# A change to a kernel

A Trainium2 kernel in Tile for eight cores. Each change is traced through the code before it is run; then its result is given, and at the end why.

## The inputs

From the reference program:

~~~python
D_MODEL = 1024
BATCH = 1
SEQ = 1024
DEPTH = 1
DEC_BATCH = 1
DEC_SEQ = 512
PAST_LEN = 128
N_META = 16
N_HEADS = 16
N_KV_HEADS = 4
HEAD_DIM = 64
GQA_GROUP = N_HEADS // N_KV_HEADS
ATTN_WIDTH = N_HEADS * HEAD_DIM
KV_WIDTH = N_KV_HEADS * HEAD_DIM
WINDOW = 128
BLOCK = 128
POOL_WINDOWS = (2, 4, 8, 16)
POOL_GROUPS = len(POOL_WINDOWS)
POOL_GROUP_WIDTH = 128
POOL_WIDTH = POOL_GROUPS * POOL_GROUP_WIDTH
N_BRANCHES = 2
IN_WIDTH = ATTN_WIDTH + 2 * KV_WIDTH + POOL_WIDTH + N_BRANCHES * D_MODEL
D_FF = 4 * D_MODEL
LN_EPS = 1e-5
DEEPNORM_ALPHA = float((2 * DEPTH) ** 0.25)
DEEPNORM_BETA = float((8 * DEPTH) ** -0.25)
kernel_name = "hybrid_swa_pool_deepnorm_encoder"
F32 = jnp.float32
_first_inputs = setup_float32
_narrow_inputs = setup_float32
~~~

The reference program's inputs, by name, type and shape, before any split over the cores:

~~~text
x_prompt: bfloat16 [1, 1024, 1024]
x_sample: bfloat16 [1, 512, 1024]
meta_tokens: bfloat16 [16, 1024]
ln_emb_g: bfloat16 [1024]
ln_emb_b: bfloat16 [1024]
w_in: bfloat16 [1, 1024, 4096]
sink: bfloat16 [1, 16]
w_pool: bfloat16 [1, 4, 128, 128]
pool_scale: bfloat16 [1, 512]
w_bo_attn: bfloat16 [1, 1024, 1024]
w_bo_pool: bfloat16 [1, 512, 1024]
w_out: bfloat16 [1, 1024, 1024]
ln1_g: bfloat16 [1, 1024]
ln1_b: bfloat16 [1, 1024]
w_mlp1: bfloat16 [1, 1024, 4096]
b_mlp1: bfloat16 [1, 4096]
w_mlp2: bfloat16 [1, 4096, 1024]
b_mlp2: bfloat16 [1, 1024]
ln2_g: bfloat16 [1, 1024]
ln2_b: bfloat16 [1, 1024]
~~~

## The kernel

This version passes the check below. Parts that the changes do not touch are left out, as marked.

~~~python
import numpy as np
import ml_dtypes
from concourse import mybir
import concourse.bass as bass
from concourse.libnrt import PhysicalAddress, get_dma_mask_from_physical, logical_to_physical_core_id
from concourse.tile import collective_barrier_group_sizes
from concourse.masks import make_identity
BF = mybir.dt.bfloat16
F32 = mybir.dt.float32
ALU = mybir.AluOpType
ACT = mybir.ActivationFunctionType
AX = mybir.AxisListType
NC = 8
ALPHA = float(2.0 ** 0.25)
EPS = 1e-5
GROUPS = [list(range(8))]
BIG = 1e30
def input_shard_spec():
    return {}
def _tables():
    rel = np.zeros((NC, 128, 736), np.float32)
    q = np.arange(128)
# ... lines 23 to 62 left out
def kernel(tc, ins, outs):
    nc = tc.nc
    V, S, G, T = nc.vector, nc.scalar, nc.gpsimd, nc.tensor
    rel_np, slope_np, band_np, inv_np = _tables()
    rel_d = nc.inline_tensor(rel_np, "rel_tab")
    slope_d = nc.inline_tensor(slope_np, "slope_tab")
    band_d = nc.inline_tensor(band_np, "band_tab")
    inv_d = nc.inline_tensor(inv_np, "inv_tab")
    pid = nc.partition_id()
    lo_n = (pid + 7) % 8
    hi_n = (pid + 1) % 8
    def after(inst, prev):
        tc.add_manual_dep(inst.ins, prev.ins.name, mybir.DependencyInfo(mybir.DependencyClass.Sync, mybir.DependencyReason.DATA), reason="order")
    def places(arm):
        root = arm.logical - arm.logical % 8
        phys = [logical_to_physical_core_id(root + i, arm.node_id_4, trn_type="TRN2") for i in range(8)]
        return arm.logical % 8, phys, lambda a, b: get_dma_mask_from_physical(phys[a], phys[b])
    from contextlib import ExitStack
    with ExitStack() as st:
        cst = st.enter_context(tc.sbuf_pool(name="cst", bufs=1))
        wp = st.enter_context(tc.sbuf_pool(name="wp", bufs=1))
        ph = ExitStack()
        p1 = ph.enter_context(tc.sbuf_pool(name="p1", bufs=1))
        wk = ph.enter_context(tc.sbuf_pool(name="wk", bufs=2))
        ps = st.enter_context(tc.psum_pool(name="ps", bufs=1))
        def mm_tile(name="mm"):
            return ps.tile([128, 512], F32, name=name, tag="mm", bufs=3)
        def s_tile(name="sp"):
            return ps.tile([128, 512], F32, name=name, tag="s", bufs=2)
        def t_tile(name="tp"):
            return ps.tile([128, 1024], BF, name=name, tag="pt", bufs=2)
        xa = p1.tile([128, 1024], BF, name="xa")
        xb = p1.tile([128, 1024], BF, name="xb")
        xp, xs, mt = ins["x_prompt"], ins["x_sample"], ins["meta_tokens"]
        vec = cst.tile([68, 128], BF, name="vec")
        vrow = {}
        r0 = 0
        for nm, nr in (("ln_emb_g", 8), ("ln_emb_b", 8), ("ln1_g", 8), ("ln1_b", 8), ("pool_scale", 4), ("b_mlp1", 32)):
            vrow[nm] = (r0, nr)
            r0 += nr
        def ld_vec(eng, nm):
            r, n = vrow[nm]
            src = ins[nm][:] if nm.startswith("ln_emb") else ins[nm][0]
            eng.dma_start(out=vec[r:r + n, :], in_=src.rearrange("(r c) -> r c", c=128))
        win = ins["w_in"][0].rearrange("(k p) c -> p k c", p=128)
        def wbig(i):
            return wp.tile([128, 4096], BF, name=f"wb{i}", tag="wb", bufs=12)
        def ld_in(n, c0):
            t = wbig(n)[:].rearrange("p (k c) -> p k c", k=8)
            return t, nc.sync.dma_start(out=t, in_=win[:, :, c0:c0 + 512])
        wkv = wbig(0)[:].rearrange("p (k c) -> p k c", k=8)
        nc.sync.dma_start(out=xb[64:80, :], in_=mt[:, :])
        ld_vec(G, "ln_emb_g")
        ld_vec(G, "ln_emb_b")
        S.dma_start(out=xa[:], in_=xp[0, bass.ds(pid * 128, 128), :])
        S.dma_start(out=xb[0:64, :], in_=xs[0, bass.ds(pid * 64, 64), :])
        nc.sync.dma_start(out=xb[80:88, :], in_=xp[0, bass.ds(lo_n * 128 + 120, 8), :])
        nc.sync.dma_start(out=xb[88:96, :], in_=xp[0, bass.ds(hi_n * 128, 8), :])
        nc.sync.dma_start(out=xb[96:104, :], in_=xs[0, bass.ds(lo_n * 64 + 56, 8), :])
        nc.sync.dma_start(out=xb[104:112, :], in_=xs[0, bass.ds(hi_n * 64, 8), :])
        S.dma_start(out=wkv[:, :, 0:256], in_=win[:, :, 1024:1280])
        S.dma_start(out=wkv[:, :, 256:512], in_=win[:, :, 1280:1536])
        ident = cst.tile([128, 128], BF, name="ident")
        make_identity(nc, ident[:])
        ones = cst.tile([128, 128], BF, name="ones")
        G.memset(ones[:], 1.0)
        epsc = cst.tile([128, 3], F32, name="epsc")
        V.memset(epsc[:, 0:1], EPS)
        V.memset(epsc[:, 1:2], EPS / (ALPHA * ALPHA))
        V.memset(epsc[:, 2:3], -0.5)
        rel = p1.tile([128, 736], BF, name="rel")
        S.dma_start(out=rel[:], in_=rel_d[bass.ds(pid, 1), :, :].squeeze(0))
        slp = cst.tile([128, 8], F32, name="slp")
        G.dma_start(out=slp[:], in_=slope_d[:, :])
        snk16 = cst.tile([128, 16], BF, name="snk16")
        G.dma_start(out=snk16[:], in_=ins["sink"][0].partition_broadcast(128))
        wq0, _ = ld_in(1, 0)
        wu, d_wu = ld_in(2, 1536)
        band = p1.tile([128, 2, 4, 192], BF, name="band")
        inv = p1.tile([128, 4, 192], F32, name="inv")
        wpool = wp.tile([128, 4, 128], BF, name="wpool")
        wq1, d_wq1 = ld_in(3, 512)
        nsnk = cst.tile([128, 24], F32, name="nsnk")
        V.tensor_scalar_mul(nsnk[:, 0:16], snk16[:], -1.0)
        sv = snk16[:].rearrange("p (q e) -> p e q", e=2)
        for e in range(2):
            V.tensor_scalar_mul(nsnk[e * 64:(e + 1) * 64, 16:24], sv[e * 64:(e + 1) * 64, e, :], -1.0)
        def stats(x, n, tag):
            stt = cst.tile([128, 2, 6], F32, name="stt", tag=tag + "st", bufs=2)
            for h in range(2):
                V.bn_stats(stt[:n, h, :], x[:n, h * 512:(h + 1) * 512])
            mv = cst.tile([128, 2], F32, name="mv", tag=tag + "mv", bufs=2)
            V.bn_aggr(mv[:n], stt[:n])
            return mv
        def rstd(mv, n, eps_col, tag):
            rs = cst.tile([128, 2], F32, name="rs", tag=tag + "rs", bufs=2)
            S.activation(rs[:n, 0:1], mv[:n, 1:2], ACT.Sqrt, bias=epsc[:n, eps_col:eps_col + 1])
            V.reciprocal(rs[:n, 1:2], rs[:n, 0:1])
            return rs
        xT = cst.tile([128, 8, 240], BF, name="xT")
        xh = [wk.tile([128, 1024], BF, name="xh") for _ in range(2)]
        mva = stats(xa, 128, "e")
        rsa = rstd(mva, 128, 0, "e")
        nba = cst.tile([128, 1], F32, name="nba")
        V.scalar_tensor_tensor(nba[:], mva[:, 0:1], -1.0, rsa[:, 1:2], op0=ALU.mult, op1=ALU.mult)
        S.activation(xh[0][:], xa[:], ACT.Identity, bias=nba[:, 0:1], scale=rsa[:, 1:2])
        mvb = stats(xb, 112, "e")
        rsb = rstd(mvb, 112, 0, "e")
        V.tensor_scalar(xh[1][:112], xb[:112], mvb[:112, 0:1], rsb[:112, 1:2], op0=ALU.subtract, op1=ALU.mult)
        vps = t_tile("vps")
        T.transpose(vps[:, 0:16], vec[0:16, :], ident[0:16, 0:16])
        vc = cst.tile([128, 68], F32, name="vc")
        V.tensor_copy(vc[:, 0:16], vps[:, 0:16])
        embg, embb, l1g, l1b, psc, b1c = (vc[:, a:b] for a, b in ((0, 8), (8, 16), (16, 24), (24, 32), (32, 36), (36, 68)))
        for k in range(8):
            tp = t_tile() if k % 2 else ps.tile([128, 1024], BF, name="tps", tag="s", bufs=2)
            T.transpose(tp[:, 0:128], xh[0][:, k * 128:(k + 1) * 128], ident[:])
            T.transpose(tp[:, 128:240], xh[1][:112, k * 128:(k + 1) * 128], ident[:112, :112])
            if k % 2:
                S.activation(xT[:, k, :], tp[:, 0:240], ACT.Identity, bias=embb[:, k:k + 1], scale=embg[:, k:k + 1])
            else:
                V.tensor_scalar(xT[:, k, :], tp[:, 0:240], embg[:, k:k + 1], embb[:, k:k + 1], op0=ALU.mult, op1=ALU.add)
        R = p1.tile([128, 5, 640], BF, name="R")
        KM = p1.tile([128, 2, 16], BF, name="KM")
        VB = p1.tile([128, 3, 256], BF, name="VB")
        G.memset(VB[64:128, 2, :], 0.0)
        left = collective_barrier_group_sizes(8, nc.trn_type)
        tok = p1.tile([128, 1], F32, name="tok")
        G.memset(tok[:], 0.0)
        xch = ExitStack()
        cc = xch.enter_context(tc.collective(replica_groups=GROUPS, shared_outs=[R[:], VB[:]], sems=1 + len(left)))
        for p in range(2):
            acc = mm_tile()
            for k in range(8):
                T.matmul(acc[:, 0:208], lhsT=wkv[:, k, p * 128:(p + 1) * 128], rhs=xT[:, k, 0:208], start=(k == 0), stop=(k == 7))
            V.tensor_copy(R[:, 2, p * 128:(p + 1) * 128], acc[:, 0:128])
            S.copy(R[:, 2, 512 + p * 64:512 + (p + 1) * 64], acc[:, 128:192])
            S.copy(KM[:, p, :], acc[:, 192:208])
        acc = mm_tile()
        for k in range(8):
            T.matmul(acc[:, 0:256], lhsT=xT[:, k, 0:128], rhs=wkv[:, k, 256:512], start=(k == 0), stop=(k == 7))
        V.tensor_copy(R[:, 2, 256:512], acc[:, 0:256])
        acc = mm_tile()
        for k in range(8):
            T.matmul(acc[0:80, 0:256], lhsT=xT[:, k, 128:208], rhs=wkv[:, k, 256:512], start=(k == 0), stop=(k == 7))
        S.copy(VB[0:64, 1, :], acc[0:64, 0:256])
        V.tensor_copy(VB[64:80, 2, :], acc[64:80, 0:256])
        for arm in tc.SwitchCoreId([mybir.EngineType.Pool], n=256):
            me, phys, mask = places(arm)
            total = 0
            for d in (-1, 1, -2, 2):
                src = (me - d) % 8
                total += (2 if abs(d) == 2 else 2) * bin(mask(src, me)).count("1")
            for d in (1, -1, 2, -2):
                to = (me + d) % 8
                pa = PhysicalAddress.from_phys(phys[to], node_id=arm.node_id_4)
                s = 2 - d
                kw = dict(remote_sem=cc.sems[0], pid=pa.pnc, routing_id=pa.rid, dma_engine_mask=mask(me, to))
                c = 0 if abs(d) == 1 else 512
                cc.remote_dma(R[:, s, c:640], R[:, 2, c:640], **kw)
                h = 64 * (s % 2)
                cc.remote_dma(VB[h:h + 64, s // 2, :], VB[0:64, 1, :], **kw)
            cc.wait_inc(cc.sems[0], total, acquire=[R[:], VB[:]])
        units = []
        for p in range(2):
            for isb in (False, True):
                for a in range(2):
                    for i in range(2 if isb else 4):
                        units.append((p, isb, a, i))
        tts = {}
        def gen_bias(n):
            p, isb, a, i = units[n]
            j = 2 * p + a
            t = p1.tile([128, 404], F32, name="tt", tag="tt", bufs=10)
            if isb:
                G.tensor_scalar(t[:, 0:336], rel[:, 400:736], slp[:, 2 * j + i:2 * j + i + 1], 1.0, op0=ALU.mult, op1=ALU.mult)
                c = 16 + 2 * j + i
                G.tensor_copy(t[:, 336:337], nsnk[:, c:c + 1])
            else:
                G.tensor_scalar(t[:, 0:400], rel[:, 0:400], 2.0 ** (-(4 * j + i + 1) / 2.0), 1.0, op0=ALU.mult, op1=ALU.mult)
                c = 4 * j + i
                G.tensor_copy(t[:, 400:401], nsnk[:, c:c + 1])
            tts[n] = t
        qT = p1.tile([128, 8, 192], BF, name="qT")
        ev = 0
        def qtile(p, i):
            w = (wq0, wq1)[p]
            acc = mm_tile()
            for k in range(8):
                for a in range(2):
                    T.matmul(acc[a * 64:(a + 1) * 64, 0:192], lhsT=w[:, k, a * 256 + i * 64:a * 256 + (i + 1) * 64], rhs=xT[:, k, 0:192], start=(k == 0), stop=(k == 7))
            if i % 2:
                return S.mul(qT[:, 4 * p + i, :], acc[:, 0:192], -0.125)
            return V.tensor_scalar_mul(qT[:, 4 * p + i, :], acc[:, 0:192], -0.125)
# ... lines 257 to 261 left out
        after(nc.sync.dma_start(out=wpool[:], in_=ins["w_pool"][0].rearrange("g c d -> c g d")), q0)
        vec2 = cst.tile([52, 128], BF, name="vec2")
# ... lines 264 to 286 left out
        for i in range(8):
# ... lines 288 to 290 left out
            if i == 0:
                for n, nm in enumerate(("ln1_g", "ln1_b", "ln2_g", "ln2_b", "b_mlp2")):
                    b = cst.tile([128, 1024], BF, name=f"bc{n}")
                    after(nc.sync.dma_start(out=b[:], in_=ins[nm][0].partition_broadcast(128)), q0)
                    bc.append(b)
        w2v = ins["w_mlp2"][0].rearrange("(k p) c -> p k c", p=128)
        w2 = []
        for i in range(8):
            tv = wbig(8 + i)[:].rearrange("p (k c) -> p k c", k=4)
            nc.sync.dma_start(out=tv, in_=w2v[:, 4 * i:4 * i + 4, :])
            w2.append(tv)
        for n in range(10):
            gen_bias(n)
        for i in range(1, 4):
            qtile(0, i)
        u1 = p1.tile([128, 512], BF, name="u1")
        u2 = p1.tile([128, 512], BF, name="u2")
        for ut, o, n in ((u1, 0, 128), (u2, 128, 112)):
            acc = mm_tile()
            for k in range(8):
                T.matmul(acc[0:n, :], lhsT=xT[:, k, o:o + n], rhs=wu[:, k, :], start=(k == 0), stop=(k == 7))
            S.copy(ut[0:n, :], acc[0:n, :])
        vps2 = t_tile("vps2")
        T.transpose(vps2[:, 0:52], vec2[:, :], ident[0:52, 0:52])
        V.tensor_copy(vc[:, 16:68], vps2[:, 0:52])
        dT = p1.tile([128, 4, 192], BF, name="dT")
# ... lines 317 to 321 left out
        yp = p1.tile([128, 4, 192], BF, name="yp")
        def ypool(g):
            acc = mm_tile()
            T.matmul(acc[:, 0:192], lhsT=wpool[:, g, :], rhs=dT[:, g, :], start=True, stop=True)
            V.tensor_scalar(yp[:, g, :], acc[:, 0:192], psc[:, g:g + 1], None, op0=ALU.mult)
# ... lines 327 to 329 left out
        tg = cst.tile([128, 16, 192], BF, name="tg")
        mB = cst.tile([128, 8, 192], BF, name="mB")
        mT = cst.tile([128, 8, 192], BF, name="mT")
        tanhs = []
        def gate(n):
            acc = mm_tile()
            w = wg[((n // 4) + 2) % 4]
            for k in range(8):
                T.matmul(acc[:, 0:192], lhsT=w[:, k, (n % 4) * 128:(n % 4 + 1) * 128], rhs=xT[:, k, 0:192], start=(k == 0), stop=(k == 7))
            tanhs.append(S.activation(tg[:, n, :], acc[:, 0:192], ACT.Tanh, scale=0.5))
        def bpool(f):
            acc = mm_tile()
            for k in range(4):
                T.matmul(acc[:, 0:192], lhsT=wbp[:, k, f * 128:(f + 1) * 128], rhs=yp[:, k, :], start=(k == 0), stop=(k == 3))
            V.scalar_tensor_tensor(mB[:, f, :], tg[:, 8 + f, :], 1.0, acc[:, 0:192], op0=ALU.add, op1=ALU.mult)
        fillers = [(gate, 8 + n) for n in range(8)] + [(gate, n) for n in range(8)] + [(bpool, f) for f in range(8)]
        def fill(n):
            for _ in range(n):
                if fillers:
                    f, arg = fillers.pop(0)
                    f(arg)
        oT = cst.tile([128, 8, 192], BF, name="oT")
        ptb = [p1.tile([128, 2, 404], BF, name=f"ptb{n}") for n in range(2)]
        for t in ptb:
            G.memset(t[:, :, 336:404], 0.0)
        nptb = 0
        steps = [units[i:i + 2] for i in range(0, 24, 2)]
        state = {}
        PTs = {}
        def scores(s):
            nonlocal nptb
            p, isb, a, i0 = steps[s][0]
            r = slice(a * 64, (a + 1) * 64)
            L = 336 if isb else 400
            if isb:
                Pt = ptb[nptb % 2]
                nptb += 1
            else:
                Pt = wk.tile([128, 2, 404], BF, name="Pt", bufs=4)
            mn = wk.tile([128, 2], F32, name="mn", bufs=4)
            ls = wk.tile([128, 2], F32, name="ls", bufs=4)
            for e in range(2):
                n = 2 * s + e
                i = i0 + e
                sp = s_tile()
                if isb:
                    for h in range(2):
                        T.matmul(sp[h * 64:(h + 1) * 64, 0:320], lhsT=qT[r, 4 * p + 2 * i + h, 128:192], rhs=R[r, :, 512 + p * 64:512 + (p + 1) * 64], start=True, stop=True)
                        T.matmul(sp[h * 64:(h + 1) * 64, 320:336], lhsT=qT[r, 4 * p + 2 * i + h, 128:192], rhs=KM[r, p, :], start=True, stop=True)
                    c = 16 + 2 * (2 * p + a) + i
                else:
                    T.matmul(sp[:, 0:384], lhsT=qT[r, 4 * p + i, 0:128], rhs=R[r, 1:4, p * 128:(p + 1) * 128], start=True, stop=True)
                    T.matmul(sp[:, 384:400], lhsT=qT[r, 4 * p + i, 0:128], rhs=KM[r, p, :], start=True, stop=True)
                    c = 4 * (2 * p + a) + i
                t = tts[n]
                V.tensor_tensor_reduce(out=t[:, 0:L], in0=sp[:, 0:L], in1=t[:, 0:L], scale=1.0, scalar=nsnk[:, c:c + 1], op0=ALU.add, op1=ALU.min, accum_out=mn[:, e:e + 1])
                S.activation(Pt[:, e, 0:L + 1], t[:, 0:L + 1], ACT.Exp, bias=mn[:, e:e + 1], scale=-1.0, accum_out=ls[:, e:e + 1])
                if n + 10 < 24:
                    gen_bias(n + 10)
            state[s] = (Pt, ls)
        def norm(s):
            p, isb, a, i0 = steps[s][0]
            Pt, ls = state[s]
            L = 336 if isb else 400
            rl = wk.tile([128, 2], F32, name="rl", bufs=4)
            V.reciprocal(rl[:], ls[:])
            for e in range(2):
                V.tensor_scalar(Pt[:, e, 0:L], Pt[:, e, 0:L], rl[:, e:e + 1], None, op0=ALU.mult)
        def trans(s):
            p, isb, a, i0 = steps[s][0]
            Pt, ls = state[s]
            key = (p, isb, a)
            if key not in PTs:
                PTs[key] = wk.tile([128, 3, 256], BF, name="PTb", bufs=2) if isb else wk.tile([128, 4, 512], BF, name="PT", bufs=3)
            PT = PTs[key]
            tp = t_tile("tpp")
            for e in range(2):
                for c in range(3):
                    T.transpose(tp[:, c * 256 + e * 128:c * 256 + (e + 1) * 128], Pt[:, e, c * 128:(c + 1) * 128], ident[:])
                if not isb:
                    T.transpose(tp[64:80, 768 + e * 128:768 + (e + 1) * 128], Pt[:, e, 384:400], ident[:])
            q = i0 * 128
            src = tp[:, 0:768].rearrange("p (c q) -> p c q", c=3)
            if s % 3 == 2:
                S.copy(PT[:, 0:3, q:q + 256], src)
            else:
                V.tensor_copy(PT[:, 0:3, q:q + 256], src)
            if not isb:
                if s % 3 == 2:
                    V.tensor_copy(PT[64:80, 3, q:q + 256], tp[64:80, 768:1024])
                else:
                    S.copy(PT[64:80, 3, q:q + 256], tp[64:80, 768:1024])
        def pv(p, isb):
            ob = ps.tile([128, 512], F32, name="ob", tag="o", bufs=1)
            w = 256 if isb else 512
            for c in range(3):
                for a in range(2):
                    j = 2 * p + a
                    T.matmul(ob[a * 64:(a + 1) * 64, 0:w], lhsT=VB[:, c, j * 64:(j + 1) * 64] if isb else R[:, 1 + c, 256 + j * 64:256 + (j + 1) * 64], rhs=PTs[(p, isb, a)][:, c, 0:w], start=(c == 0), stop=(isb and c == 2))
            if not isb:
                for a in range(2):
                    j = 2 * p + a
                    T.matmul(ob[a * 64:(a + 1) * 64, 0:512], lhsT=VB[64:80, 2, j * 64:(j + 1) * 64], rhs=PTs[(p, isb, a)][64:80, 3, :], start=False, stop=True)
            if isb:
                V.tensor_copy(oT[:, 4 * p:4 * p + 4, 128:192], ob[:, 0:256].rearrange("p (i q) -> p i q", i=4))
            else:
                V.tensor_copy(oT[:, 4 * p:4 * p + 4, 0:128], ob[:, 0:512].rearrange("p (i q) -> p i q", i=4))
        last_step = {}
        for s, (u0, u1_) in enumerate(steps):
            last_step[s] = (u0[0], u0[1]) if s == len(steps) - 1 or steps[s + 1][0][:2] != u0[:2] else None
        for s in range(len(steps) + 3):
            if s < len(steps):
                scores(s)
            if 0 <= s - 1 < len(steps):
                norm(s - 1)
            fill(1)
            if 0 <= s - 2 < len(steps):
                trans(s - 2)
            fill(1)
            if 0 <= s - 3 and last_step[s - 3]:
                pv(*last_step[s - 3])
        fill(99)
        signalled = 0
        for n, size in enumerate(left):
            if n:
                cc.wait_inc(cc.sems[n], signalled, acquire=[tok[:]])
            sig = cc.remote_sem_update_broadcast(cc.sems[1 + n], replica_group_size=size, release=[tok[:]]).ins
            signalled = sig.remote_sem_inc()
        cc.wait_inc(cc.sems[len(left)], signalled, acquire=[tok[:]])
        xch.close()
        for f in range(8):
            acc = mm_tile()
            for k in range(8):
                T.matmul(acc[:, 0:192], lhsT=wba[k // 4][:, k % 4, f * 128:(f + 1) * 128], rhs=oT[:, k, :], start=(k == 0), stop=(k == 7))
            t = wk.tile([128, 192], BF, name="t1")
            V.scalar_tensor_tensor(t[:], tg[:, f, :], 1.0, acc[:, 0:192], op0=ALU.add, op1=ALU.mult)
            V.tensor_tensor(mT[:, f, :], t[:], mB[:, f, :], op=ALU.add)
        scr = cst.tile([128, 1], F32, name="scr")
        after(S.activation(scr[:], epsc[:, 0:1], ACT.Sqrt), tanhs[-1])
        ph.close()
        p2 = st.enter_context(tc.sbuf_pool(name="p2", bufs=1, reuse_waits="tile"))
        wk2 = st.enter_context(tc.sbuf_pool(name="wk2", bufs=3, reuse_waits="tile"))
        yT = p2.tile([128, 8, 192], BF, name="yT")
        yg = p2.tile([128, 8, 194], BF, name="yg")
        sq = p2.tile([128, 8, 192], BF, name="sq")
        V.tensor_copy(yg[:, :, 192:193], l1g.unsqueeze(2))
        V.tensor_copy(yg[:, :, 193:194], l1b.unsqueeze(2))
        smp = ps.tile([128, 512], F32, name="smp", tag="s", bufs=2)
        sqp = ps.tile([128, 512], F32, name="sqp", tag="s", bufs=2)
        def stat(k):
            T.matmul(smp[:, 0:192], lhsT=ones[:], rhs=yT[:, k, :], start=(k == 0), stop=(k == 7))
            T.matmul(sqp[:, 0:192], lhsT=ones[:], rhs=sq[:, k, :], start=(k == 0), stop=(k == 7))
# ... lines 482 to 490 left out
        mu = p2.tile([128, 192], F32, name="mu")
        nrsf = p2.tile([128, 192], F32, name="nrsf")
        hT = p2.tile([128, 32, 192], BF, name="hT")
        def up_mm(f):
            m = f % 6
            acc = mm_tile() if m < 3 else ps.tile([128, 512], F32, name="mo", tag="o", bufs=1) if m == 3 else ps.tile([128, 512], F32, name="mp", tag="pt", bufs=2)
            for k in range(8):
                T.matmul(acc[:, 0:194], lhsT=w1[f // 4][:, k, (f % 4) * 128:(f % 4 + 1) * 128], rhs=yg[:, k, :], start=(k == 0), stop=(k == 7))
            return acc
        def up_ev(f, acc):
            cz = wk2.tile([128, 2], F32, name="cz")
            V.tensor_copy(cz[:], acc[:, 192:194])
            V.tensor_tensor(cz[:, 1:2], cz[:, 1:2], b1c[:, f:f + 1], op=ALU.add)
            t = wk2.tile([128, 192], F32, name="tz")
            V.scalar_tensor_tensor(t[:], mu[:], cz[:, 0:1], acc[:, 0:192], op0=ALU.mult, op1=ALU.subtract)
            t2 = wk2.tile([128, 192], F32, name="tz2")
            G.tensor_tensor(t2[:], t[:], nrsf[:], op=ALU.mult)
            t3 = wk2.tile([128, 192], BF, name="tz3")
            S.activation(t3[:], t2[:], ACT.Relu, bias=cz[:, 1:2])
            S.activation(hT[:, f, :], t3[:], ACT.Square)
# ... lines 511 to 513 left out
        mu2 = p2.tile([128, 192], F32, name="mu2")
        var = p2.tile([128, 192], F32, name="var")
        sd1 = p2.tile([128, 192], F32, name="sd1")
# ... lines 517 to 526 left out
        up_ev(31, accs[31])
        def res_rows(n0, n, reps):
            tp = t_tile("ty")
            for h in range(reps):
                for k in range(8):
                    T.transpose(tp[h * 64:h * 64 + n, k * 128:(k + 1) * 128], yT[:, k, n0:n0 + n], ident[:])
            return tp
# ... lines 534 to 539 left out
        bA = p2.tile([128, 1024], BF, name="bA")
        V.scalar_tensor_tensor(bA[:], bc[1][:], ALPHA, bc[4][:], op0=ALU.mult, op1=ALU.add)
        resA = p2.tile([128, 1024], F32, name="resA")
# ... lines 543 to 547 left out
        resB = p2.tile([128, 512], F32, name="resB")
        gB = p2.tile([128, 512], BF, name="gB")
        oB = p2.tile([128, 512], BF, name="oB")
        bB = p2.tile([128, 512], BF, name="bB")
# ... lines 552 to 561 left out
        pair = p2.tile([128, 2, 128], F32, name="pair")
# ... lines 563 to 566 left out
        y2 = p2.tile([128, 1024], F32, name="y2")
        zA = p2.tile([128, 1024], BF, name="zA")
        zB = p2.tile([128, 512], BF, name="zB")
        yB = p2.tile([128, 512], F32, name="yB")
        evA = [p2.tile([128, 7, 512], BF, name=f"evA{h}") for h in range(2)]
        evB = [p2.tile([128, 7, 256], BF, name=f"evB{h}") for h in range(2)]
# ... lines 573 to 576 left out
        with tc.collective(replica_groups=GROUPS, shared_outs=[t[:] for t in evA + evB], sems=4) as cc:
            def gather(evs, z, sems, first):
                w = z[:].shape[1] // 2
                for arm in tc.SwitchCoreId([mybir.EngineType.Pool], n=256):
                    me, phys, mask = places(arm)
                    if me == 0:
                        if first:
                            cc.wait_entry_barrier(synchronizes=[t[:] for t in evA + evB])
                        for ev, sem in zip(evs, sems):
                            cc.wait_inc(sem, sum(bin(mask(i, 0)).count("1") for i in range(1, 8)), acquire=[ev[:]])
                    else:
                        pa = PhysicalAddress.from_phys(phys[0], node_id=arm.node_id_4)
# ... lines 589 to 604 left out
            stB = p2.tile([128, 6], F32, name="stB")
            V.bn_stats(stB[:], yB[:])
            mvB = p2.tile([128, 2], F32, name="mvB")
# ... lines 608 to 611 left out
            ms = p2.tile([128, 6], F32, name="ms")
# ... lines 613 to 631 left out
~~~

## The check

Each version is built for the chip and then run in the instruction-level simulator with its race detector on. The run must end, and the outputs must be finite and agree with the reference within bounds. A version can fail by a data race, a semaphore race, a deadlock, NaN or inf, wrong values, a read of memory that it has not written, or a refusal by the build. The simulator fills memory that was never written with NaN and refuses most reads of bytes that still belong to an earlier tile. Tile gives a tile its slot at its first write; tiles of one tag take their slots in the order in which the code first writes them, while other ready work may be reordered; a deadlock over slots is found when the kernel is built.

## Change 1, to the kernel above

~~~diff
--- before.py
+++ after.py
@@ -91,8 +91,24 @@
             return ps.tile([128, 512], F32, name=name, tag="s", bufs=2)
         def t_tile(name="tp"):
             return ps.tile([128, 1024], BF, name=name, tag="pt", bufs=2)
+        R = p1.tile([128, 5, 640], BF, name="R")
+        KM = p1.tile([128, 2, 16], BF, name="KM")
+        VB = p1.tile([128, 3, 256], BF, name="VB")
+        left = collective_barrier_group_sizes(8, nc.trn_type)
+        tok = p1.tile([128, 1], F32, name="tok")
+        G.memset(tok[:], 0.0)
+        G.memset(VB[64:128, 2, :], 0.0)
+        xch = ExitStack()
+        cc = xch.enter_context(tc.collective(replica_groups=GROUPS, shared_outs=[R[:], VB[:]], sems=2 + len(left)))
+        epsc = cst.tile([128, 3], F32, name="epsc")
+        V.memset(epsc[:, 0:1], EPS)
+        V.memset(epsc[:, 1:2], EPS / (ALPHA * ALPHA))
+        V.memset(epsc[:, 2:3], -0.5)
+        scr = cst.tile([128, 2], F32, name="scr")
+        S.activation(scr[:, 0:1], epsc[:, 0:1], ACT.Sqrt)
         xa = p1.tile([128, 1024], BF, name="xa")
         xb = p1.tile([128, 1024], BF, name="xb")
+        xc = p1.tile([32, 1024], BF, name="xc")
         xp, xs, mt = ins["x_prompt"], ins["x_sample"], ins["meta_tokens"]
         vec = cst.tile([68, 128], BF, name="vec")
         vrow = {}
@@ -111,31 +127,27 @@
             t = wbig(n)[:].rearrange("p (k c) -> p k c", k=8)
             return t, nc.sync.dma_start(out=t, in_=win[:, :, c0:c0 + 512])
         wkv = wbig(0)[:].rearrange("p (k c) -> p k c", k=8)
-        nc.sync.dma_start(out=xb[64:80, :], in_=mt[:, :])
+        G.dma_start(out=xb[64:80, :], in_=mt[:, :])
         ld_vec(G, "ln_emb_g")
         ld_vec(G, "ln_emb_b")
-        S.dma_start(out=xa[:], in_=xp[0, bass.ds(pid * 128, 128), :])
-        S.dma_start(out=xb[0:64, :], in_=xs[0, bass.ds(pid * 64, 64), :])
-        nc.sync.dma_start(out=xb[80:88, :], in_=xp[0, bass.ds(lo_n * 128 + 120, 8), :])
-        nc.sync.dma_start(out=xb[88:96, :], in_=xp[0, bass.ds(hi_n * 128, 8), :])
-        nc.sync.dma_start(out=xb[96:104, :], in_=xs[0, bass.ds(lo_n * 64 + 56, 8), :])
-        nc.sync.dma_start(out=xb[104:112, :], in_=xs[0, bass.ds(hi_n * 64, 8), :])
-        S.dma_start(out=wkv[:, :, 0:256], in_=win[:, :, 1024:1280])
-        S.dma_start(out=wkv[:, :, 256:512], in_=win[:, :, 1280:1536])
+        nc.sync.dma_start(out=xa[:], in_=xp[0, bass.ds(pid * 128, 128), :])
+        nc.sync.dma_start(out=xb[0:64, :], in_=xs[0, bass.ds(pid * 64, 64), :])
+        nc.sync.dma_start(out=wkv[:, :, 0:256], in_=win[:, :, 1024:1280])
+        nc.sync.dma_start(out=wkv[:, :, 256:512], in_=win[:, :, 1280:1536])
         ident = cst.tile([128, 128], BF, name="ident")
         make_identity(nc, ident[:])
         ones = cst.tile([128, 128], BF, name="ones")
         G.memset(ones[:], 1.0)
-        epsc = cst.tile([128, 3], F32, name="epsc")
-        V.memset(epsc[:, 0:1], EPS)
-        V.memset(epsc[:, 1:2], EPS / (ALPHA * ALPHA))
-        V.memset(epsc[:, 2:3], -0.5)
         rel = p1.tile([128, 736], BF, name="rel")
         S.dma_start(out=rel[:], in_=rel_d[bass.ds(pid, 1), :, :].squeeze(0))
         slp = cst.tile([128, 8], F32, name="slp")
-        G.dma_start(out=slp[:], in_=slope_d[:, :])
+        S.dma_start(out=slp[:], in_=slope_d[:, :])
         snk16 = cst.tile([128, 16], BF, name="snk16")
-        G.dma_start(out=snk16[:], in_=ins["sink"][0].partition_broadcast(128))
+        S.dma_start(out=snk16[:], in_=ins["sink"][0].partition_broadcast(128))
+        G.dma_start(out=xc[0:8, :], in_=xp[0, bass.ds(lo_n * 128 + 120, 8), :])
+        G.dma_start(out=xc[8:16, :], in_=xp[0, bass.ds(hi_n * 128, 8), :])
+        G.dma_start(out=xc[16:24, :], in_=xs[0, bass.ds(lo_n * 64 + 56, 8), :])
+        G.dma_start(out=xc[24:32, :], in_=xs[0, bass.ds(hi_n * 64, 8), :])
         wq0, _ = ld_in(1, 0)
         wu, d_wu = ld_in(2, 1536)
         band = p1.tile([128, 2, 4, 192], BF, name="band")
@@ -160,15 +172,13 @@
             V.reciprocal(rs[:n, 1:2], rs[:n, 0:1])
             return rs
         xT = cst.tile([128, 8, 240], BF, name="xT")
-        xh = [wk.tile([128, 1024], BF, name="xh") for _ in range(2)]
+        xh = [wk.tile([128, 1024], BF, name="xh", bufs=3) for _ in range(3)]
         mva = stats(xa, 128, "e")
         rsa = rstd(mva, 128, 0, "e")
-        nba = cst.tile([128, 1], F32, name="nba")
-        V.scalar_tensor_tensor(nba[:], mva[:, 0:1], -1.0, rsa[:, 1:2], op0=ALU.mult, op1=ALU.mult)
-        S.activation(xh[0][:], xa[:], ACT.Identity, bias=nba[:, 0:1], scale=rsa[:, 1:2])
-        mvb = stats(xb, 112, "e")
-        rsb = rstd(mvb, 112, 0, "e")
-        V.tensor_scalar(xh[1][:112], xb[:112], mvb[:112, 0:1], rsb[:112, 1:2], op0=ALU.subtract, op1=ALU.mult)
+        V.tensor_scalar(xh[0][:], xa[:], mva[:, 0:1], rsa[:, 1:2], op0=ALU.subtract, op1=ALU.mult)
+        mvb = stats(xb, 80, "e")
+        rsb = rstd(mvb, 80, 0, "e")
+        V.tensor_scalar(xh[1][:80], xb[:80], mvb[:80, 0:1], rsb[:80, 1:2], op0=ALU.subtract, op1=ALU.mult)
         vps = t_tile("vps")
         T.transpose(vps[:, 0:16], vec[0:16, :], ident[0:16, 0:16])
         vc = cst.tile([128, 68], F32, name="vc")
@@ -177,20 +187,11 @@
         for k in range(8):
             tp = t_tile() if k % 2 else ps.tile([128, 1024], BF, name="tps", tag="s", bufs=2)
             T.transpose(tp[:, 0:128], xh[0][:, k * 128:(k + 1) * 128], ident[:])
-            T.transpose(tp[:, 128:240], xh[1][:112, k * 128:(k + 1) * 128], ident[:112, :112])
+            T.transpose(tp[:, 128:208], xh[1][:80, k * 128:(k + 1) * 128], ident[:80, :80])
             if k % 2:
-                S.activation(xT[:, k, :], tp[:, 0:240], ACT.Identity, bias=embb[:, k:k + 1], scale=embg[:, k:k + 1])
+                S.activation(xT[:, k, 0:208], tp[:, 0:208], ACT.Identity, bias=embb[:, k:k + 1], scale=embg[:, k:k + 1])
             else:
-                V.tensor_scalar(xT[:, k, :], tp[:, 0:240], embg[:, k:k + 1], embb[:, k:k + 1], op0=ALU.mult, op1=ALU.add)
-        R = p1.tile([128, 5, 640], BF, name="R")
-        KM = p1.tile([128, 2, 16], BF, name="KM")
-        VB = p1.tile([128, 3, 256], BF, name="VB")
-        G.memset(VB[64:128, 2, :], 0.0)
-        left = collective_barrier_group_sizes(8, nc.trn_type)
-        tok = p1.tile([128, 1], F32, name="tok")
-        G.memset(tok[:], 0.0)
-        xch = ExitStack()
-        cc = xch.enter_context(tc.collective(replica_groups=GROUPS, shared_outs=[R[:], VB[:]], sems=1 + len(left)))
+                V.tensor_scalar(xT[:, k, 0:208], tp[:, 0:208], embg[:, k:k + 1], embb[:, k:k + 1], op0=ALU.mult, op1=ALU.add)
         for p in range(2):
             acc = mm_tile()
             for k in range(8):
@@ -200,40 +201,59 @@
             S.copy(KM[:, p, :], acc[:, 192:208])
         acc = mm_tile()
         for k in range(8):
-            T.matmul(acc[:, 0:256], lhsT=xT[:, k, 0:128], rhs=wkv[:, k, 256:512], start=(k == 0), stop=(k == 7))
-        V.tensor_copy(R[:, 2, 256:512], acc[:, 0:256])
-        acc = mm_tile()
-        for k in range(8):
             T.matmul(acc[0:80, 0:256], lhsT=xT[:, k, 128:208], rhs=wkv[:, k, 256:512], start=(k == 0), stop=(k == 7))
         S.copy(VB[0:64, 1, :], acc[0:64, 0:256])
         V.tensor_copy(VB[64:80, 2, :], acc[64:80, 0:256])
+        acc = mm_tile()
+        for k in range(8):
+            T.matmul(acc[:, 0:256], lhsT=xT[:, k, 0:128], rhs=wkv[:, k, 256:512], start=(k == 0), stop=(k == 7))
+        V.tensor_copy(R[:, 2, 256:512], acc[:, 0:256])
         for arm in tc.SwitchCoreId([mybir.EngineType.Pool], n=256):
             me, phys, mask = places(arm)
-            total = 0
-            for d in (-1, 1, -2, 2):
-                src = (me - d) % 8
-                total += (2 if abs(d) == 2 else 2) * bin(mask(src, me)).count("1")
-            for d in (1, -1, 2, -2):
+            got = sum(2 * bin(mask((me - d) % 8, me)).count("1") for d in (-1, 1, -2, 2))
+            sent = sum(2 * bin(mask(me, (me + d) % 8)).count("1") for d in (-1, 1, -2, 2))
+            def send(d, dst, src):
                 to = (me + d) % 8
                 pa = PhysicalAddress.from_phys(phys[to], node_id=arm.node_id_4)
+                cc.remote_dma(dst, src, remote_sem=cc.sems[0], local_sem=cc.sems[1], pid=pa.pnc, routing_id=pa.rid, dma_engine_mask=mask(me, to))
+            for d in (1, -1, 2, -2):
                 s = 2 - d
-                kw = dict(remote_sem=cc.sems[0], pid=pa.pnc, routing_id=pa.rid, dma_engine_mask=mask(me, to))
-                c = 0 if abs(d) == 1 else 512
-                cc.remote_dma(R[:, s, c:640], R[:, 2, c:640], **kw)
                 h = 64 * (s % 2)
-                cc.remote_dma(VB[h:h + 64, s // 2, :], VB[0:64, 1, :], **kw)
-            cc.wait_inc(cc.sems[0], total, acquire=[R[:], VB[:]])
+                send(d, VB[h:h + 64, s // 2, :], VB[0:64, 1, :])
+            for d in (2, -2):
+                send(d, R[:, 2 - d, 512:640], R[:, 2, 512:640])
+            for d in (1, -1):
+                send(d, R[:, 2 - d, :], R[:, 2, :])
+            cc.wait_inc(cc.sems[0], got, acquire=[R[:], VB[:]])
+            cc.wait_inc(cc.sems[1], sent, acquire_for_writing=[R[:], VB[:]], block_collective=True)
+        mvc = stats(xc, 32, "e")
+        rsc = rstd(mvc, 32, 0, "e")
+        V.tensor_scalar(xh[2][:32], xc[:], mvc[:32, 0:1], rsc[:32, 1:2], op0=ALU.subtract, op1=ALU.mult)
+        tpc = t_tile("tpc")
+        for k in range(8):
+            T.transpose(tpc[:, k * 32:(k + 1) * 32], xh[2][:32, k * 128:(k + 1) * 128], ident[:32, :32])
+        hx = wk.tile([128, 8, 32], F32, name="hx", bufs=1)
+        V.tensor_tensor(hx[:], tpc[:, 0:256].rearrange("p (k c) -> p k c", k=8), embg.unsqueeze(2).broadcast_to([128, 8, 32]), op=ALU.mult)
+        V.tensor_tensor(xT[:, :, 208:240], hx[:], embb.unsqueeze(2).broadcast_to([128, 8, 32]), op=ALU.add)
+        sel = p1.tile([128, 128], BF, name="sel")
+        G.memset(sel[:], 0.0)
+        for i in range(4):
+            G.tensor_copy(sel[64:80, 32 * i:32 * i + 16], ident[64:80, 64:80])
+        VM = p1.tile([128, 256], BF, name="VM")
+        acc = mm_tile()
+        T.matmul(acc[:, 0:256], lhsT=sel[64:80, :], rhs=VB[64:80, 2, :], start=True, stop=True)
+        V.tensor_copy(VM[:], acc[:, 0:256])
         units = []
         for p in range(2):
             for isb in (False, True):
-                for a in range(2):
-                    for i in range(2 if isb else 4):
+                for i in range(2 if isb else 4):
+                    for a in range(2):
                         units.append((p, isb, a, i))
         tts = {}
         def gen_bias(n):
             p, isb, a, i = units[n]
             j = 2 * p + a
-            t = p1.tile([128, 404], F32, name="tt", tag="tt", bufs=10)
+            t = p1.tile([128, 404], F32, name="tt", tag="tt", bufs=9)
             if isb:
                 G.tensor_scalar(t[:, 0:336], rel[:, 400:736], slp[:, 2 * j + i:2 * j + i + 1], 1.0, op0=ALU.mult, op1=ALU.mult)
                 c = 16 + 2 * j + i
@@ -299,7 +319,7 @@
             tv = wbig(8 + i)[:].rearrange("p (k c) -> p k c", k=4)
             nc.sync.dma_start(out=tv, in_=w2v[:, 4 * i:4 * i + 4, :])
             w2.append(tv)
-        for n in range(10):
+        for n in range(9):
             gen_bias(n)
         for i in range(1, 4):
             qtile(0, i)
@@ -352,14 +372,16 @@
         ptb = [p1.tile([128, 2, 404], BF, name=f"ptb{n}") for n in range(2)]
         for t in ptb:
             G.memset(t[:, :, 336:404], 0.0)
+        pms = [p1.tile([128, 2, 128], BF, name=f"pms{n}") for n in range(2)]
+        for t in pms:
+            G.memset(t[:], 0.0)
         nptb = 0
         steps = [units[i:i + 2] for i in range(0, 24, 2)]
         state = {}
         PTs = {}
         def scores(s):
             nonlocal nptb
-            p, isb, a, i0 = steps[s][0]
-            r = slice(a * 64, (a + 1) * 64)
+            p, isb, _, i = steps[s][0]
             L = 336 if isb else 400
             if isb:
                 Pt = ptb[nptb % 2]
@@ -368,68 +390,73 @@
                 Pt = wk.tile([128, 2, 404], BF, name="Pt", bufs=4)
             mn = wk.tile([128, 2], F32, name="mn", bufs=4)
             ls = wk.tile([128, 2], F32, name="ls", bufs=4)
-            for e in range(2):
-                n = 2 * s + e
-                i = i0 + e
-                sp = s_tile()
-                if isb:
-                    for h in range(2):
-                        T.matmul(sp[h * 64:(h + 1) * 64, 0:320], lhsT=qT[r, 4 * p + 2 * i + h, 128:192], rhs=R[r, :, 512 + p * 64:512 + (p + 1) * 64], start=True, stop=True)
-                        T.matmul(sp[h * 64:(h + 1) * 64, 320:336], lhsT=qT[r, 4 * p + 2 * i + h, 128:192], rhs=KM[r, p, :], start=True, stop=True)
-                    c = 16 + 2 * (2 * p + a) + i
-                else:
-                    T.matmul(sp[:, 0:384], lhsT=qT[r, 4 * p + i, 0:128], rhs=R[r, 1:4, p * 128:(p + 1) * 128], start=True, stop=True)
-                    T.matmul(sp[:, 384:400], lhsT=qT[r, 4 * p + i, 0:128], rhs=KM[r, p, :], start=True, stop=True)
-                    c = 4 * (2 * p + a) + i
+            sps = [s_tile(), s_tile()]
+            for h in range(2 if isb else 1):
+                for meta in range(2):
+                    for a in range(2):
+                        r = slice(a * 64, (a + 1) * 64)
+                        if isb:
+                            rhs = KM[r, p, :] if meta else R[r, :, 512 + p * 64:512 + (p + 1) * 64]
+                            o = sps[a][h * 64:(h + 1) * 64, 320:336] if meta else sps[a][h * 64:(h + 1) * 64, 0:320]
+                            T.matmul(o, lhsT=qT[r, 4 * p + 2 * i + h, 128:192], rhs=rhs, start=True, stop=True)
+                        else:
+                            rhs = KM[r, p, :] if meta else R[r, 1:4, p * 128:(p + 1) * 128]
+                            o = sps[a][:, 384:400] if meta else sps[a][:, 0:384]
+                            T.matmul(o, lhsT=qT[r, 4 * p + i, 0:128], rhs=rhs, start=True, stop=True)
+            for a in range(2):
+                n = 2 * s + a
+                c = 16 + 2 * (2 * p + a) + i if isb else 4 * (2 * p + a) + i
                 t = tts[n]
-                V.tensor_tensor_reduce(out=t[:, 0:L], in0=sp[:, 0:L], in1=t[:, 0:L], scale=1.0, scalar=nsnk[:, c:c + 1], op0=ALU.add, op1=ALU.min, accum_out=mn[:, e:e + 1])
-                S.activation(Pt[:, e, 0:L + 1], t[:, 0:L + 1], ACT.Exp, bias=mn[:, e:e + 1], scale=-1.0, accum_out=ls[:, e:e + 1])
-                if n + 10 < 24:
-                    gen_bias(n + 10)
+                V.tensor_tensor_reduce(out=t[:, 0:L], in0=sps[a][:, 0:L], in1=t[:, 0:L], scale=1.0, scalar=nsnk[:, c:c + 1], op0=ALU.add, op1=ALU.min, accum_out=mn[:, a:a + 1])
+                S.activation(Pt[:, a, 0:L + 1], t[:, 0:L + 1], ACT.Exp, bias=mn[:, a:a + 1], scale=-1.0, accum_out=ls[:, a:a + 1])
+                if n + 9 < 24:
+                    gen_bias(n + 9)
             state[s] = (Pt, ls)
         def norm(s):
-            p, isb, a, i0 = steps[s][0]
+            p, isb, _, i = steps[s][0]
             Pt, ls = state[s]
-            L = 336 if isb else 400
             rl = wk.tile([128, 2], F32, name="rl", bufs=4)
             V.reciprocal(rl[:], ls[:])
-            for e in range(2):
-                V.tensor_scalar(Pt[:, e, 0:L], Pt[:, e, 0:L], rl[:, e:e + 1], None, op0=ALU.mult)
+            for a in range(2):
+                L = 336 if isb else 384
+                V.tensor_scalar(Pt[:, a, 0:L], Pt[:, a, 0:L], rl[:, a:a + 1], None, op0=ALU.mult)
+                if not isb:
+                    V.tensor_scalar(pms[p][:, a, 32 * i:32 * i + 16], Pt[:, a, 384:400], rl[:, a:a + 1], None, op0=ALU.mult)
         def trans(s):
-            p, isb, a, i0 = steps[s][0]
+            p, isb, _, i = steps[s][0]
             Pt, ls = state[s]
-            key = (p, isb, a)
+            key = (p, isb)
             if key not in PTs:
-                PTs[key] = wk.tile([128, 3, 256], BF, name="PTb", bufs=2) if isb else wk.tile([128, 4, 512], BF, name="PT", bufs=3)
-            PT = PTs[key]
+                PTs[key] = (wk.tile([128, 3, 2, 256], BF, name="PTb", bufs=1) if isb else wk.tile([128, 3, 2, 512], BF, name="PT", bufs=2), None if isb else wk.tile([128, 2, 128], BF, name="PTm", bufs=2))
+            PT, PTm = PTs[key]
             tp = t_tile("tpp")
-            for e in range(2):
+            for a in range(2):
                 for c in range(3):
-                    T.transpose(tp[:, c * 256 + e * 128:c * 256 + (e + 1) * 128], Pt[:, e, c * 128:(c + 1) * 128], ident[:])
-                if not isb:
-                    T.transpose(tp[64:80, 768 + e * 128:768 + (e + 1) * 128], Pt[:, e, 384:400], ident[:])
-            q = i0 * 128
-            src = tp[:, 0:768].rearrange("p (c q) -> p c q", c=3)
+                    T.transpose(tp[:, c * 256 + a * 128:c * 256 + (a + 1) * 128], Pt[:, a, c * 128:(c + 1) * 128], ident[:])
+                if not isb and i == 3:
+                    T.transpose(tp[:, 768 + a * 128:768 + (a + 1) * 128], pms[p][:, a, :], ident[:])
+            src = tp[:, 0:768].rearrange("p (c a q) -> p c a q", c=3, a=2)
+            dst = PT[:, :, :, i * 128:(i + 1) * 128]
             if s % 3 == 2:
-                S.copy(PT[:, 0:3, q:q + 256], src)
+                S.copy(dst, src)
             else:
-                V.tensor_copy(PT[:, 0:3, q:q + 256], src)
-            if not isb:
-                if s % 3 == 2:
-                    V.tensor_copy(PT[64:80, 3, q:q + 256], tp[64:80, 768:1024])
-                else:
-                    S.copy(PT[64:80, 3, q:q + 256], tp[64:80, 768:1024])
+                V.tensor_copy(dst, src)
+            if not isb and i == 3:
+                S.copy(PTm[:], tp[:, 768:1024].rearrange("p (a q) -> p a q", a=2))
         def pv(p, isb):
             ob = ps.tile([128, 512], F32, name="ob", tag="o", bufs=1)
             w = 256 if isb else 512
+            PT, PTm = PTs[(p, isb)]
             for c in range(3):
                 for a in range(2):
                     j = 2 * p + a
-                    T.matmul(ob[a * 64:(a + 1) * 64, 0:w], lhsT=VB[:, c, j * 64:(j + 1) * 64] if isb else R[:, 1 + c, 256 + j * 64:256 + (j + 1) * 64], rhs=PTs[(p, isb, a)][:, c, 0:w], start=(c == 0), stop=(isb and c == 2))
+                    T.matmul(ob[a * 64:(a + 1) * 64, 0:w], lhsT=VB[:, c, j * 64:(j + 1) * 64] if isb else R[:, 1 + c, 256 + j * 64:256 + (j + 1) * 64], rhs=PT[:, c, a, :], start=(c == 0), stop=(isb and c == 2))
             if not isb:
-                for a in range(2):
-                    j = 2 * p + a
-                    T.matmul(ob[a * 64:(a + 1) * 64, 0:512], lhsT=VB[64:80, 2, j * 64:(j + 1) * 64], rhs=PTs[(p, isb, a)][64:80, 3, :], start=False, stop=True)
+                for i in range(4):
+                    for a in range(2):
+                        j = 2 * p + a
+                        r = slice(32 * i, 32 * i + 16)
+                        T.matmul(ob[a * 64:(a + 1) * 64, i * 128:(i + 1) * 128], lhsT=VM[r, j * 64:(j + 1) * 64], rhs=PTm[r, a, :], start=False, stop=(i == 3), tile_position=(32 * i, 64 * a))
             if isb:
                 V.tensor_copy(oT[:, 4 * p:4 * p + 4, 128:192], ob[:, 0:256].rearrange("p (i q) -> p i q", i=4))
             else:
@@ -442,20 +469,19 @@
                 scores(s)
             if 0 <= s - 1 < len(steps):
                 norm(s - 1)
-            fill(1)
             if 0 <= s - 2 < len(steps):
                 trans(s - 2)
-            fill(1)
+            fill(1 if s in (2, 5, 8) else 2 if s < 12 else 1)
             if 0 <= s - 3 and last_step[s - 3]:
                 pv(*last_step[s - 3])
         fill(99)
         signalled = 0
         for n, size in enumerate(left):
             if n:
-                cc.wait_inc(cc.sems[n], signalled, acquire=[tok[:]])
-            sig = cc.remote_sem_update_broadcast(cc.sems[1 + n], replica_group_size=size, release=[tok[:]]).ins
+                cc.wait_inc(cc.sems[1 + n], signalled, acquire=[tok[:]])
+            sig = cc.remote_sem_update_broadcast(cc.sems[2 + n], replica_group_size=size, release=[tok[:]]).ins
             signalled = sig.remote_sem_inc()
-        cc.wait_inc(cc.sems[len(left)], signalled, acquire=[tok[:]])
+        cc.wait_inc(cc.sems[1 + len(left)], signalled, acquire=[tok[:]])
         xch.close()
         for f in range(8):
             acc = mm_tile()
@@ -464,8 +490,7 @@
             t = wk.tile([128, 192], BF, name="t1")
             V.scalar_tensor_tensor(t[:], tg[:, f, :], 1.0, acc[:, 0:192], op0=ALU.add, op1=ALU.mult)
             V.tensor_tensor(mT[:, f, :], t[:], mB[:, f, :], op=ALU.add)
-        scr = cst.tile([128, 1], F32, name="scr")
-        after(S.activation(scr[:], epsc[:, 0:1], ACT.Sqrt), tanhs[-1])
+        after(S.activation(scr[:, 1:2], epsc[:, 0:1], ACT.Sqrt), tanhs[-1])
         ph.close()
         p2 = st.enter_context(tc.sbuf_pool(name="p2", bufs=1, reuse_waits="tile"))
         wk2 = st.enter_context(tc.sbuf_pool(name="wk2", bufs=3, reuse_waits="tile"))
~~~

### Trace

1. Hunks in order.
 - Top: `R`, `KM`, `VB`, `tok`, `epsc`, the collective (now `2 + len(left)` sems) and `scr` [128, 2] move up; a Sqrt activation and `xc` [32, 1024] are new.
 - Loads: queues change; halo rows go to `xc`.
 - Norm: `xh` gets three bufs; `xT` is written as 0:208.
 - Exchange: `VB` before `R` KV; `local_sem=cc.sems[1]`, two waits.
 - After it: halo norm into `xT[:, :, 208:240]` through `tpc`, `hx`; `sel`, `VM`.
 - Units: `i` outer, `a` inner; `tt` 10 to 9 bufs.
 - `pms` and `PTm` are new; `scores`, `norm`, `trans` handle both `a` per step, and `pv` changes with them; `PT`, `PTb` resized.
 - Fill schedule, barrier sem indices and second `scr` column.

2. `scr` and `epsc`. `V.memset(epsc[:, 0:1], EPS)` precedes `S.activation(scr[:, 0:1], epsc[:, 0:1], ...)`; the late activation writes column 1 of the same tile. Closed.

3. Halo. Old rows 80:112 of `xb` held lo prompt, hi prompt, lo sample, hi sample; `xc` rows 0:32 hold the same order. Is 208:240 written before a reader? K, V and q use columns up to 208. `u2` takes `o=128, n=112`, hence 128:240, and comes after `V.tensor_tensor(xT[:, :, 208:240], ...)`. `tpc` uses columns 0:256 of one bank, and the DVE op has one PSUM input. `stats` with tag "e" is called three times on two bufs: the third needs `mva` and `rsa` free, whose last reader, the `xh[0]` normalisation, is earlier in the code. Closed by that line.

4. Exchange. d=1 goes to s=1, `VB[64:128, 0]`; d=-1 to s=3, `VB[64:128, 1]`; d=2 to s=0, `VB[0:64, 0]`; d=-2 to s=4, `VB[0:64, 2]`. None touches the zeroed `VB[64:128, 2]`. Each direction sends two DMAs: `VB`, plus `R` either 512:640 (|d|=2) or whole (|d|=1). `got` counts 2 per source, as the old `total` did. `sent` counts 2 per destination through `mask(me, to)`. Whether the local semaphore rises once per engine, like the remote one, is not printed; the two formulas are at least parallel. Nothing there contradicts the code.

5. Barrier sems. sems[0] remote, sems[1] local, then signals on `2 + n`. For n=1 the wait is on sems[2], which n=0 signalled; the final wait is on `1 + len(left)`, the last signalled. Count `2 + len(left)` covers the highest index. Closed.

6. `sel` and `VM`. `sel[64:80, 32*i:32*i+16]` receives `ident[64:80, 64:80]`, so the matmul puts meta V row k at partitions 32i+k for i=0..3, zeros elsewhere. `VB[64:80, 2, :]` was written by `V.tensor_copy` from `acc[64:80]`, before the acquire. K=16 starts at partition 64 for both operands. Values close.

7. Bias order. `units[2*s + a]` is (p, isb, a, i), and `scores` uses `n = 2*s + a`, c from the same a and i. n=0: (0, False, 0, 0); n=13: s=6, (1, False, 1, 0); n=23: (1, True, 1, 1). Slot for n+9 reuses that of n, whose Exp stands just before `gen_bias(n + 9)`. Closed.

8. `scores` on PE. a=0 reads partitions 0:64, a=1 reads 64:128: two row tiles that may overlap. Do they share a bank? `sps = [s_tile(), s_tile()]` gives each `a` its own tile, so its own bank. Within one `sps[a]` the rows stay the same for both `meta` and both `h`. Closed by the separate tiles.

9. `norm` and `trans`. Meta probabilities go to `pms[p][:, a, 32*i:32*i+16]`; the gaps are zero by the memset. The transpose happens at i=3: s=3 is normed at loop trip 4, transposed at trip 5, so all four i are present. Column map: `c*256 + a*128` matches `(c a q)`; `dst` is `PT[:, :, :, i*128:...]`. Slots: PTb has one buf; its second tile is first written at trip 12, after `pv(0, True)` at trip 8. Two PT tiles cover p=0,1. Closed.

10. Space, bytes per partition padded to 32.
 - `wp`: 12*8192 + 1024 = 99328.
 - `cst`: vec, ident, ones 768; epsc, slp, snk16 96; nsnk 96; stats 256; xT 3840; vc 288; vec2 256; bc 10240; tg 6144; mB, mT, oT 9216; scr 32: 31232.
 - `p1`: R, KM, VB, tok 8032; xa, xb, xc 6144; rel 1472; band, inv 6144; sel, VM 768; tt 9*1632 = 14688; qT 3072; u1, u2 2048; dT, yp 3072; ptb 3264; pms 1024: 49728.
 - `wk`: xh 6144; hx 1024; Pt 6528; mn, ls, rl 384; PT 12288; PTb 3072; PTm 1024; t1 768: 31232.
 - Total 211520, against about 208 KiB. It fits by about 1,300 as far as the printed tiles go; a tenth `tt` would not.

11. `pv`. One `ob` tile, tag "o", one bank. Main part: K=128, `c` 0..2, `a` 0..1, outputs at partitions 0:64 and 64:128. Then the meta part: `T.matmul(ob[a*64:(a+1)*64, i*128:(i+1)*128], lhsT=VM[r, ...], rhs=PTm[r, a, :], ..., tile_position=(32 * i, 64 * a))`, with `r = slice(32*i, 32*i+16)`.
 Hand run: (i=0, a=0) uses row tile 0, column tile 0, writes partitions 0:64, columns 0:128. (0, 1) uses row tile 0, column tile 64, partitions 64:128. (1, 0) uses row tile 32, column tile 0, partitions 0:64, columns 128:256. (3, 1) uses row tile 96, column tile 64, columns 384:512.
 Data: VM and PTm rows agree per i, and the accumulated columns were started at c=0, so the sums would be right if executed serially.

12. Does anything order (0, 0) against (1, 0)? They occupy different row groups of the array, so nothing in the array stops them from overlapping; the TensorE page of the Trainium skill measures starts about 4 ns apart for such tiles. Both write quadrants 0 and 1 of the same bank. Disjoint columns do not help: the PSUM page of the Trainium skill says different row tiles may not access one bank at the same time, that software must keep them apart, and that four or more fp32 columns gave the collision error. Here there are 128 columns. Tile leaves two TensorE instructions in queue order only, which is enough except across row tiles. No other-engine instruction or wait stands between the four `i`.

13. Did the replaced code have this? Its meta matmuls all read partitions 64:80, one row tile, and differed only in column tile, which may share a bank on disjoint partitions. The hazard is new. Whether the unset `stop` for i<3 matters: the Trainium skill says the last flag has no effect on the chip. Closed for the chip.

14. Weighing. Values, semaphores, slots and printed space come out consistent. The one fault found is in `pv`: matmuls from row tiles 0, 32, 64 and 96 into the single bank of `ob`, unordered, on every call with `isb` False, first at trip 6. A checker of bank conflicts should report it as a race. Residual doubt lies in whether the check models row-tile overlap, and in the local semaphore count.

Verdict before the run: it fails with a data race (chance of passing: 22 in 100).

### Result

The version failed with a data race.

~~~text
concourse.bass_interp.WorkerRaceCondition: Worker process crashed during simulation: 1 (exit code 1), 2 (exit code 1), 3 (exit code 1), 4 (exit code 1), 5 (exit code 1), 6 (exit code 1), 7 (exit code 1), 8 (exit code 1)
Worker 1 raised bass_rust.PsumBankConflict: PSUM bank conflict (core 0): PE WRITE(ob_3514) and the earlier PE WRITE(ob_3514) both use PSUM bank 7, partitions 0-31, and nothing orders them: the earlier instruction is PE instruction #772 and engine PE is only synchronized with PE instructions through #708. PSUM collision: two Tensor Engine matmuls from different row tiles (stationary operands at SBUF partitions 0 and 32, tiling mode 32x64) write the same PSUM bank quadrant (partitions 0-63 and 0-63) without ordering. The PE array runs different row tiles of one tiling mode concurrently; on trn2  [cut]
Prior Instruction I-3521 :  PE Matmult wait:S[Activation_88]>=43 out=[dt.float32@ob_3514_set:[[512, 64], [1, 128]]] in=[dt.bfloat16@PTm_3287_set:[[256, 16], [1, 128]], dt.bfloat16@VM_2864_set:[[256, 16], [1, 64]]] start_tensor_calc=False stop_tensor_calc=False tile_size=(32, 64) tile_position=(0, 0) ldweights=False  layer=timed_kernel
Current Instruction I-3523 :  PE Matmult out=[dt.float32@ob_3514_set+128:[[512, 64], [1, 128]]] in=[dt.bfloat16@PTm_3287_set+8192:[[256, 16], [1, 128]], dt.bfloat16@VM_2864_set+8192:[[256, 16], [1, 64]]] start_tensor_calc=False stop_tensor_calc=False tile_size=(32, 64) tile_position=(32, 0) ldweights=False  layer=timed_kernel
Prior Instruction Traceback:
File "kernel.py", line 476, in kernel
pv(*last_step[s - 3])
File "kernel.py", line 459, in pv
T.matmul(ob[a * 64:(a + 1) * 64, i * 128:(i + 1) * 128], lhsT=VM[r, j * 64:(j + 1) * 64], rhs=PTm[r, a, :], start=False, stop=(i == 3), tile_position=(32 * i, 64 * a))
~~~

## Trying a fix

Steps 11 and 12 found it: I-3521 at tile_position (0, 0) and I-3523 at (32, 0) both write `ob_3514` in bank 7, partitions 0-63, unordered. A repair needs one row tile for all `i`: zero-padded `VM` blocks with K=128. Two `xh` buffers pay the space.

~~~diff
--- before.py
+++ after.py
@@ -173,5 +173,5 @@
             return rs
         xT = cst.tile([128, 8, 240], BF, name="xT")
-        xh = [wk.tile([128, 1024], BF, name="xh", bufs=3) for _ in range(3)]
+        xh = [wk.tile([128, 1024], BF, name="xh", bufs=2) for _ in range(3)]
         mva = stats(xa, 128, "e")
         rsa = rstd(mva, 128, 0, "e")
@@ -240,8 +240,10 @@
         for i in range(4):
             G.tensor_copy(sel[64:80, 32 * i:32 * i + 16], ident[64:80, 64:80])
-        VM = p1.tile([128, 256], BF, name="VM")
+        VM = p1.tile([128, 4, 256], BF, name="VM")
+        G.memset(VM[:], 0.0)
         acc = mm_tile()
         T.matmul(acc[:, 0:256], lhsT=sel[64:80, :], rhs=VB[64:80, 2, :], start=True, stop=True)
-        V.tensor_copy(VM[:], acc[:, 0:256])
+        for i in range(4):
+            V.tensor_copy(VM[32 * i:32 * i + 16, i, :], acc[32 * i:32 * i + 16, 0:256])
         units = []
         for p in range(2):
@@ -456,6 +458,5 @@
                     for a in range(2):
                         j = 2 * p + a
-                        r = slice(32 * i, 32 * i + 16)
-                        T.matmul(ob[a * 64:(a + 1) * 64, i * 128:(i + 1) * 128], lhsT=VM[r, j * 64:(j + 1) * 64], rhs=PTm[r, a, :], start=False, stop=(i == 3), tile_position=(32 * i, 64 * a))
+                        T.matmul(ob[a * 64:(a + 1) * 64, i * 128:(i + 1) * 128], lhsT=VM[:, i, j * 64:(j + 1) * 64], rhs=PTm[:, a, :], start=False, stop=(i == 3))
             if isb:
                 V.tensor_copy(oT[:, 4 * p:4 * p + 4, 128:192], ob[:, 0:256].rearrange("p (i q) -> p i q", i=4))
~~~

Every matmul into `ob` now spans all 128 rows, so no two row tiles meet there. Block `i` of `VM` is zero outside rows 32i to 32i+15, and the gaps of `PTm` are zeros from `pms`, so the sums stay right. `VM` grows by 1536 bytes while `xh` gives back 2048. The third `xh` waits for transposes that stand earlier in the code. A later fault in the exchange, hidden so far, is the main risk. Chance of passing: 77 in 100.

The patched version passed the check.

The run confirms that the conflict on `ob` is gone and that the smaller `xh` and larger `VM` fit; the patched version was not run on a chip. The patch cures the fault: no row tiles are left to collide, and no wait is added between the meta matmuls. It gives up their possible overlap across four row tiles and the change's third `xh` buffer. No other printed place needs mending. One row tile for all `i` is one repair and not the only one: matmuls of different row tiles may write one bank where something orders them, and need no order where each row tile has its own bank.

## Why change 1 failed

The deciding rule stands in the message and on the PSUM page of the Trainium skill: different row tiles of one tiling mode may not write one bank and quadrant at the same time, and software must order them. Queue order does not. Before the change, one row tile, partitions 64:80, held both operands of all the meta matmuls, which protected them. A chip would be harmed: that page measures error 1004 from four fp32 columns per matmul.

The trace in hindsight. The verdict before the run was right, for the right cause; steps 12 and 13 decided it, and they hold.

The sums of step 10 hold on a recount: cst is 768+96+96+256+3840+288+256+10240+6144+9216+32 = 31232, and wk is 6144+1024+6528+384+12288+3072+1024+768 = 31232. They rest on printed tiles only, but the failing version reached simulation, which settles that it fits.

Step 14's doubt whether the check models row tiles is settled: it does. The doubt about the local semaphore count, left open in step 4, is settled for the check: the patched version keeps the `sent` formula and the wait on `cc.sems[1]`, and it passed.

To carry over. When small-K matmuls are spread over row groups by operand start partition, check that no two different row tiles of one tiling mode write the same PSUM bank and quadrant unordered; disjoint columns do not separate them.
